# A change to a kernel

A Trainium2 kernel in raw Bass. Each change is traced through the code before it is run; then its result is given, and at the end why.

## The inputs

From the reference program:

~~~python
D_MODEL = 1024
BATCH = 1
SEQ = 128
DEPTH = 2
DEC_BATCH = 1
DEC_SEQ = 128
PAST_LEN = 128
GRID_W = 64
ROPE_THETA = 10000.0
NORM_EPS = 1e-6
Q_BLOCK = 128
RET_HEADS = 4
RET_QK_DIM = 64
RET_V_DIM = 64
RET_CHUNK = 128
DIFF_HEADS = 4
DIFF_QK_DIM = 32
DIFF_V_DIM = 2 * DIFF_QK_DIM
MLA_HEADS = 8
MLA_Q_LORA = 256
MLA_KV_LORA = 128
MLA_NOPE_DIM = 64
MLA_ROPE_DIM = 32
MLA_V_DIM = 64
RET_QK_W = RET_HEADS * RET_QK_DIM
RET_V_W = RET_HEADS * RET_V_DIM
DIFF_QK_W = DIFF_HEADS * 2 * DIFF_QK_DIM
DIFF_V_W = DIFF_HEADS * DIFF_V_DIM
MLA_V_W = MLA_HEADS * MLA_V_DIM
MIX_W = RET_V_W + DIFF_V_W + MLA_V_W
IN_SPLITS = (RET_QK_W, RET_QK_W, RET_V_W, RET_V_W, DIFF_QK_W, DIFF_QK_W, DIFF_V_W, MLA_Q_LORA, MLA_KV_LORA, MLA_ROPE_DIM)
IN_W = sum(IN_SPLITS)
N_EXPERTS = 64
TOP_K = 6
N_GROUPS = 8
TOPK_GROUPS = 4
EXPERT_FF = 256
SHARED_FF = 256
ROUTED_SCALE = 2.5
EXPERT_BLOCK = 128
kernel_name = 'hybrid_ret_diff_mla_moe_dit_step'
~~~

The reference program's inputs, by name, type and shape:

~~~text
x_prompt: float32 [1, 128, 1024]
x_sample: float32 [1, 128, 1024]
cache_diff_k: float32 [1, 2, 4, 128, 64]
cache_diff_v: float32 [1, 2, 4, 128, 64]
cache_mla_ckv: float32 [1, 2, 128, 128]
cache_mla_kpe: float32 [1, 2, 128, 32]
state_ret_fwd: float32 [1, 2, 4, 64, 64]
state_ret_bwd: float32 [1, 2, 4, 64, 64]
c: float32 [1, 1024]
c_ctx: float32 [1024]
w_ada: float32 [2, 1024, 6144]
b_ada: float32 [2, 6144]
norm_mix: float32 [2, 1024]
norm_ffn: float32 [2, 1024]
norm_final: float32 [1024]
w_in: float32 [2, 1024, 2208]
ret_decay_fwd: float32 [2, 4]
ret_decay_bwd: float32 [2, 4]
diff_lambda: float32 [2, 4, 32]
diff_subln: float32 [2, 64]
mla_q_norm: float32 [2, 256]
mla_w_uq: float32 [2, 256, 768]
mla_kv_norm: float32 [2, 128]
mla_w_ukv: float32 [2, 128, 1024]
w_out: float32 [2, 1024, 1024]
router_w: float32 [2, 1024, 64]
router_bias: float32 [2, 64]
exp_w_gate: float32 [2, 64, 1024, 256]
exp_w_up: float32 [2, 64, 1024, 256]
exp_w_down: float32 [2, 64, 256, 1024]
sh_w_gate: float32 [2, 1024, 256]
sh_w_up: float32 [2, 1024, 256]
sh_w_down: float32 [2, 256, 1024]
~~~

## The kernel

This version passes the check below. Parts that the changes do not touch are left out, as marked.

~~~python
import math
from contextlib import ExitStack
import numpy as np
import concourse.bass as bass
from concourse import mybir
F32 = mybir.dt.float32
BF16 = mybir.dt.bfloat16
I32 = mybir.dt.int32
U32 = mybir.dt.uint32
ALU = mybir.AluOpType
ACT = mybir.ActivationFunctionType
AX = mybir.AxisListType
P = 128
D = 1024
NC_ = D // P
G = 2
T = G * P
DEPTH = 2
EPS = 1e-6
GRID_W = 64
ROPE_THETA = 10000.0
RET_H, RET_D = 4, 64
DIF_H, DIF_D, DIF_V = 4, 32, 64
MLA_H, MLA_N, MLA_R, MLA_V = 8, 64, 32, 64
MLA_QK = MLA_N + MLA_R
Q_LORA, KV_LORA = 256, 128
IN_W = 2208
E = 64
GROUPS = 8
TOP_G, TOP_K = 4, 6
FF = 256
ROUTED_SCALE = 2.5
FIXED = 4
TURNS = 10
QUAD_CAP, PAIR_CAP = 32, 64
ROUNDS = 2 + 2 * TURNS
PER_TURN = 6
UP_TURN, DOWN_TURN = 1, 2
ARENA = 18816
TAKEN, NEVER = 3.0e38, -3.0e38
def quad_at(m):
    return FIXED + PER_TURN * m
def pair_at(m):
    return FIXED + PER_TURN * m + 4
CONSTS = ["ident", "ones", "cols", "rot_d", "cos_d", "sin_d", "fwd", "bwd", "before", "iota",
          "order"]
EARLY = 3
SMALL_W = G * NC_ + DEPTH * 6 * NC_ + 4 * NC_
EARLY_W = EARLY * P + SMALL_W
CO = {n: P * i + (SMALL_W if i >= EARLY else 0) for i, n in enumerate(CONSTS)}
COL = {"i+1": 0, "C-i": 1, "C-1-i": 2, "i": 3, "eps": 4, "sel": 5, "first": 13, "sum": 14, "cap": 16}
FIRST_W = len(CONSTS) * P + SMALL_W
ROWS_TO = 4 * 512 + DEPTH * (64 + 64 + KV_LORA + Q_LORA + 128 + 8)
LATE_W = ROWS_TO + P + 2 * MLA_R
def angles(dim):
    i = np.arange(P)
    freqs = ROPE_THETA ** (-np.arange(0, dim // 2, 2, dtype=np.float32) / (dim // 2))
    ar = (i // GRID_W)[:, None] * freqs[None, :].astype(np.float32)
    ac = (i % GRID_W)[:, None] * freqs[None, :].astype(np.float32)
    return np.concatenate([ar, ar, ac, ac], axis=-1).astype(np.float32)
def latent_tables():
    ang = angles(MLA_R)
    sign = np.repeat(np.array([-1.0, 1.0, -1.0, 1.0], np.float32), MLA_R // 4)
    cos, sin = np.cos(ang), np.sin(ang) * sign
    rows = np.zeros((P, P), np.float32)
    rows[MLA_N:MLA_QK], rows[MLA_QK:] = cos.T, sin.T
    return np.concatenate([rows, cos, sin], axis=1)
def shape_constants():
    AT = {n: k for k, n in enumerate(CONSTS)}
# ... lines 70 to 108 left out
ADA_AT = [{"P3": [4, 5], "P4": [6], "UQ": [7], "M": [8, 9], "P0a": [10], "P0b": [11], "P1a": [12, 13], "P1b": [14, 15]},
          {"P3": [17], "P4": [18], "UQ": [19], "M": [20], "P0a": [21], "P0b": [22], "P1b": [23]}]
ADA_NORM = {2: 16}
ADA_BY = [4, 6]
THIRD = 2048
LOADED_EARLY = [(("w_in", 0, 2), ("chunks", 0, 2)), (("w_in", 0, 3), ("chunks", 0, 2)), (("mla", 0, 0), ("ada", 0, 6)),
# ... lines 115 to 117 left out
    def ada(l, *places):
        out.extend(("ada", n // 12, n % 12) for at in places for n in ADA_AT[l].get(at, []))
# ... lines 120 to 139 left out
def load_order(used):
    out = list(used)
    for piece, ahead_of in LOADED_EARLY:
        out.remove(piece)
        out.insert(out.index(ahead_of), piece)
    return out
def trunk(nc, t, out):
    ctx = ExitStack()
    with ctx:
        def sb(name, shape, dt=F32):
            return ctx.enter_context(nc.sbuf_tensor(name, shape, dt))
        def sem(name):
            return ctx.enter_context(nc.semaphore(name))
        RING = 4
# ... lines 154 to 158 left out
        xn, hT = xh[:, 0], xh[:, 1]
# ... lines 160 to 182 left out
        small = sb("small", [P, 512])
# ... lines 184 to 187 left out
        def carve(n, name=None):
            at[0] += n
            assert at[0] <= ARENA, at[0]
            return arena[:, at[0] - n:at[0]]
        def split(ap, *sizes):
            o, parts = 0, []
            for n in sizes:
                parts.append(ap[:, o:o + n])
                o += n
            return parts
# ... lines 198 to 220 left out
        shift_sum = arena[:, G * NC_ * E:G * NC_ * E + G * E]
# ... lines 222 to 275 left out
        PS = ctx.enter_context(nc.psum_tensor("PS", [P, 8, 512], F32))
        def C(name, w=P, parts=P):
            return cst[0:parts, CO[name]:CO[name] + w]
        def col(name, w=1):
            o = CO["cols"] + COL[name]
            return cst[:, o:o + w]
        ident = C("ident")
        def r_bias(l):
            return rows[:, l, 0:64]
        def r_subln(l):
            return rows[:, l, 64:128]
        def r_kvn(l):
            return rows[:, l, 128:128 + KV_LORA]
        def r_qn(l):
            return rows[:, l, 256:256 + Q_LORA]
        def r_lam(l):
            return rows[:, l, 512:640]
        def r_dec(l):
            return rows[:, l, 640:648]
        def bc(ap, axis, n):
            u = ap.unsqueeze(axis)
            s = list(u.shape)
            s[axis] = n
            return u.to_broadcast(s)
        names = """const_in x_in small_in gain_in router_in router_done weights_used store_done
            gate_done up_done down_done sh_down order_ready sh_dn_in fixed_dn_in last_fixed_in
            quad_gate_in quad_up_in quad_dn_in pair_gate_in pair_up_in pair_dn_in
            cond_ready caches_placed
            tables_in chunk_r chunk_sel chunk_amp ada_r ada_sel ada_mod
            sq_ready sq_summed ss_ready std_ready rstd_ready rstd_spread xn_ready h_a h_d amp_ready
            proj qk_ready rv_ready dq_ready dk_ready cq_raw latent_std cqn_ready ckvn_ready
            decay_args decay_exps
# ... lines 308 to 317 left out
        S = {n: sem(n) for n in names}
# ... lines 319 to 347 left out
        UQ, UKV = 2 * MLA_H * P, MLA_H * (MLA_N + MLA_V)
        def w_ada_view(it):
            _, l, q = it
            third, quarter = divmod(q, 4)
            return t["w_ada"][l].rearrange("(p c) n -> p c n", c=NC_)[:, 2 * quarter:2 * quarter + 2,
                                                                      third * THIRD:(third + 1) * THIRD]
# ... lines 354 to 356 left out
        def ada_here(step, l, *places):
            for at in places:
                for n in ADA_AT[l].get(at, []):
                    step(n)
        PIECE_AT = {2: 1, 3: 2, 0: 3, 1: 4}
        def projected(eng, l, k, part):
            if part == 0:
                eng.wait_ge(S["proj"], 4 * l + PIECE_AT[k])
            else:
                eng.wait_ge(S["weights_used"], number[("w_in", l, k)] + 1)
        STEPS = (((0, 1), (2, 3), (4, 5), (6,), (7,)), ((0, 1), (2, 3), (4, 5), (6, 7)))
        def steps_of(k):
            return STEPS[(k + 1) % 2]
        def x_steps(k):
            return sum(len(steps_of(i)) for i in range(1, k + 1))
        SECOND_D = 3
        def h_d_count(k, c):
            return (k // 2) * (NC_ + SECOND_D) + (k % 2) * NC_ + (min(c + 1, SECOND_D) if k % 2 else c + 1)
        def k_bank(h):
            return 1 + h % 3
        def value_bank(l, g):
            return (2 if l == 0 else 4) + g
        def v_bank(k):
            return (5, 4, 6)[k]
        def wo_bank(c):
            return (0, 0, 1, 1, 3, 3, 6, 7)[c]
        UNITS = 6
        NEG_MAX, SUM, MAX, INV_SUM = range(4)
        def maps_of(i):
            return 8 if i % 3 == 0 else 4
        def unit_bank(i):
            return 2 * (i % 2)
        def unit_scale(i):
            return (DIF_D if i < 3 else MLA_QK) ** -0.5
        def map_at(i, j):
            w = 8 * P // maps_of(i)
            return PS[:, unit_bank(i) + j % 2, j // 2 * w:j // 2 * w + w]
        def unit_small(i, what):
            o = 340 + 16 * what + 8 * (i % 2)
            return small[:, o:o + maps_of(i)]
        def chain(eng, own):
            count = [0]
            def link(ins):
                count[0] += 1
                ins.then_inc(own, 1)
                eng.wait_ge(own, count[0])
            told = {}
            def settle(name):
                told[name] = told.get(name, 0) + 1
                eng.wait_ge(S[name], told[name])
            return link, settle
        def over_flag(eng, l):
            eng.wait_ge(S["flag_ready"], l + 1)
            return eng.value_load(flag_i[0:1, l:l + 1], min_val=0, max_val=1)
        BEFORE = 1
        OW = 2
        GATHERED, UPPED, TURNED, DOWNED, PE_STEPS = BEFORE + 1, BEFORE + 3, BEFORE + 4, BEFORE + 5, 6
        def expert_in(sp, l, at):
            return sp.value_load(order_i[0:1, l, at], min_val=0, max_val=E - 1)
# ... lines 416 to 433 left out
        def _(sp):
            def gate_or_up(l, x, half):
                return t[f"exp_w_{('gate', 'up')[half]}"][l, bass.ds(x, 1)].rearrange("e (p c) n -> (e p) (c n)", c=NC_)
            def down(l, x):
                return t["exp_w_down"][l, bass.ds(x, 1)].rearrange("e (p j) n -> (e p) (j n)", j=2)
            def gu_block(j, l, half):
                if j == RING:
                    return (fifth_gate, fifth_up)[half]
                if j == RING - 1 and half == 1:
                    return fourth_up
                return gu[:, expert_slot[l][j], half * NC_ * FF:(half + 1) * NC_ * FF]
            def dn_block(j):
                return (dn[:, j] if j < RING - 1 else (fourth_dn, fifth_dn)[j - RING + 1]).rearrange("p j n -> p (j n)")
            def load_fixed(j, l):
                slot = expert_slot[l][j]
                for half in range(2):
                    sp.dma_start(gu_block(j, l, half), gate_or_up(l, j, half)).then_inc(gu_loaded[slot], 16)
            def load_fixed_dn(j, l):
                sp.dma_start(dn_block(j if j < RING - 1 else RING), down(l, j)).then_inc(S["fixed_dn_in"], 16)
            def load_quad(j, l, x, part):
                if part == 2:
                    sp.dma_start(dn_block(j), down(l, x)).then_inc(S["quad_dn_in"], 16)
                else:
                    sp.dma_start(gu_block(j, l, part), gate_or_up(l, x, part)
                                 ).then_inc(S["quad_up_in" if part else "quad_gate_in"], 16)
            def load_pair(j, l, x, part):
                if part == 2:
                    sp.dma_start(dn_block(j), down(l, x)).then_inc(S["pair_dn_in"], 16)
                else:
                    sp.dma_start(gu_block(j, l, part), gate_or_up(l, x, part)
                                 ).then_inc(S["pair_up_in" if part else "pair_gate_in"], 16)
            sp.dma_start(xT[:, :, :].rearrange("p c t -> p (c t)"), t["packed_x"]).then_inc(S["x_in"], 16)
            sp.dma_start(cst[:, 0:EARLY_W], t["packed_first"][:, 0:EARLY_W]).then_inc(S["const_in"], 16)
            for l in range(DEPTH):
# ... lines 468 to 547 left out
                load_pair(RING, l, xf, 2)
                def turn_loads(m, at, last=False):
                    xl = expert_in(sp, l, at(pair_at(0) + 1))
                    xs = [expert_in(sp, l, at(quad_at(1) + j)) for j in range(4)]
# ... lines 552 to 570 left out
                with sp.Fori(0, TURNS - 2) as m:
                    turn_loads(m, lambda x: bass.ds(m * PER_TURN + x, 1))
                m = TURNS - 2
                xf = turn_loads(m, lambda x: slice(m * PER_TURN + x, m * PER_TURN + x + 1), last=True)
                xl = expert_in(sp, l, slice(pair_at(TURNS - 1) + 1, pair_at(TURNS - 1) + 2))
                for part in range(3):
# ... lines 577 to 600 left out
        def _(act):
            link, settle = chain(act, S["act_own"])
            A = nc.scalar.activation
# ... lines 604 to 607 left out
            def ada(n):
                if n % 4 < 3:
                    return
                act.wait_ge(S["weights_used"], number[items_ada[n]] + 1)
                if n // 4 == 1:
                    act.wait_ge(S["chunk_sel"], 4)
                else:
                    act.wait_ge(S["ada_sel"], n // 4 - 1)
                A(rada[:, :], PS[:, 7, :], ACT.Copy).then_inc(S["ada_r"], 1)
                settle("ada_r")
            def norm(k):
                if k % 2:
                    A(small[:, 500:501], col("eps"), ACT.Sqrt)
                for b, cs in enumerate(steps_of(k)):
                    if k == 0:
                        act.wait_ge(S["x_in"], 16)
                    else:
                        act.wait_ge(S["x_bank"], x_steps(k - 1) + b + 1)
                    A(hT[:, cs[0]:cs[-1] + 1, :], xT[:, cs[0]:cs[-1] + 1, :], ACT.Square).then_inc(S["sq_ready"], len(cs))
                act.wait_ge(S["ss_ready"], k + 1)
                sums = (small[:, 0:G], PS[:, 5, 0:2 * G:2]) if k % 2 else (small[:, 0:T], PS[:, 5, 0:T])
                A(*sums, ACT.Sqrt, bias=col("eps"), scale=1.0 / D).then_inc(S["std_ready"], 1)
                if k in ADA_NORM:
                    ada(ADA_NORM[k])
                l, w = divmod(k, 2)
                if k > 0:
                    act.wait_ge(S["amp_ready"], k)
                if k % 2:
                    A(small[:, 501:502], col("eps"), ACT.Sigmoid)
                for c in range(NC_):
                    if k == 0 and c % 2 == 0:
                        act.wait_ge(S["weights_used"], number[("chunks", 0, c // 2)] + 1)
                        if c > 0:
                            act.wait_ge(S["chunk_sel"], c // 2)
                        A(rada[:, :], PS[:, 7, :], ACT.Copy).then_inc(S["chunk_r"], 1)
                        act.wait_ge(S["chunk_amp"], c // 2 + 1)
                    act.wait_ge(S["xn_ready"], NC_ * k + c + 1)
                    for g in range(2 if k % 2 and c >= SECOND_D else 1):
                        ins = A(hT[:, c, g * P:g * P + P], xn[:, c, g * P:g * P + P], ACT.Identity, scale=amp[:, w, c, g:g + 1],
                                bias=mod[:, l, 3 * w, c, g:g + 1])
                    ins.then_inc(S["h_a"], 1)
                    if k % 2 and c == SECOND_D - 1:
                        act.wait_ge(S["logits_ready"], l + 1)
                        A(score, score, ACT.Sigmoid).then_inc(S["sig_exp"], 1)
            for l in range(DEPTH):
                U0 = UNITS * l
                def exps(i):
                    act.wait_ge(S["nb_ready"], U0 + i + 1)
                    w = 8 * P // maps_of(i)
                    for j in range(maps_of(i)):
                        ins = A(prob[:, i % 2, j * w:j * w + w], map_at(i, j), ACT.Exp,
                                bias=unit_small(i, NEG_MAX)[:, j:j + 1], scale=unit_scale(i),
                                accum_out=unit_small(i, SUM)[:, j:j + 1])
                    ins.then_inc(S["exp_done"], 1)
                def turned_maps(i):
                    act.wait_ge(S["dt_turned"], 3 * l + i + 1)
                    A(probT[:, i % 2, 0:4], PS[:, unit_bank(i), :].rearrange("p (t q) -> p t q", t=4),
                      ACT.Copy).then_inc(S["dt_out"], 1)
                def odd_half(i):
                    act.wait_ge(S["pt_turned"], 2 * (3 * l + i - 2))
                    A(probT[:, i % 2, 4:8], PS[:, unit_bank(i) + 1, :].rearrange("p (t q) -> p t q", t=4),
                      ACT.Copy).then_inc(S["pt_odd"], 1)
                def store(dst, src):
                    act.dma_start(dst, src).then_inc(S["store_done"], 16)
                    stores.append(dst)
# ... lines 673 to 680 left out
                def values_and_latent(g):
                    projected(act, l, 3, g)
                    bank = value_bank(l, g)
                    link(A(squares, PS[:, bank, 256:512], ACT.Square, accum_out=small[:, 304 + g:305 + g]))
                    A(dv_tok[:, g], PS[:, bank, 0:256], ACT.Copy)
                    A(cqn[:, g], PS[:, bank, 256:512], ACT.Copy).then_inc(S["cq_raw"], 1)
# ... lines 687 to 716 left out
                def queries(b):
                    act.wait_ge(S["uq"], 4 * l + b + 1)
                    A(qmT[:, 2 * b:2 * b + 2, :], PS[:, 5 - b % 2, :].rearrange("p (h t) -> p h t", h=2),
                      ACT.Copy).then_inc(S["qm_ready"], 1)
# ... lines 721 to 764 left out
                def value_and_gate(g):
                    projected(act, l, 1, g)
                    A(v_tok[:, g], PS[:, 5 - g, 0:256], ACT.Copy)
                    A(rgate[:, g], PS[:, 5 - g, 256:512], ACT.Silu).then_inc(S["rv_ready"], 1)
# ... lines 769 to 794 left out
                def results(n):
                    half = slice(64 * n, 64 * n + 64)
                    return A(yy[:, :, half], PS[:, 7 - n, :].rearrange("p (t c) -> p c t", c=NC_), ACT.Copy)
# ... lines 798 to 803 left out
                A(shs, PS[:, 6, :].rearrange("p (j t) -> p j t", j=2), ACT.Silu).then_inc(S["sh_silu"], 1)
                def hidden_and_results(m, u, last=False):
                    act.wait_ge(S["up_done"], m * 2 + (r0 + u + 1))
                    A(sact, PS[:, 5, 0:FF], ACT.Silu).then_inc(S["silu_ready"], 1)
                    if not last:
                        act.wait_ge(S["gathered"], m * 4 + (2 * (g0 + u + 1) + 1))
                        A(xg[:, 0:4], PS[:, 4, :].rearrange("p (c t) -> p c t", c=4), ACT.Copy).then_inc(S["xg_a"], 1)
                    for n in range(2):
                        act.wait_ge(S["down_a" if n == 0 else "down_done"], m * 2 + (r0 + u + 1))
                        results(n).then_inc(S["y_out"], 1)
# ... lines 814 to 825 left out
                              ).then_inc(o["xg"], 1)
                            act.wait_ge(o["pe"], e * (PE_STEPS * OW) + (PE_STEPS * w + UPPED))
                            A(sact, PS[:, 5, 0:FF], ACT.Silu).then_inc(o["silu"], 1)
                            for n in range(2):
                                act.wait_ge(o["pe"], e * (PE_STEPS * OW) + (PE_STEPS * w + DOWNED + n))
                                results(n).then_inc(o["y"], 1)
                hidden_and_results(TURNS - 1, 3, last=True)
            A(small[:, 500:501], col("eps"), ACT.Sqrt)
            for b in range(4):
                half, g = divmod(b, 2)
                act.wait_ge(S["turned_y"], b + 1)
                A(hT[:, 2 * b:2 * b + 2, :].rearrange("p c t -> p (c t)"), PS[:, 4 + 2 * g + half, :], ACT.Square,
                  accum_out=small[:, 2 * g + half:2 * g + half + 1]).then_inc(S["sq_ready"], 1)
            act.wait_ge(S["y_ms"], 1)
            A(small[:, 6:8], small[:, 4:6], ACT.Sqrt, bias=col("eps"), scale=1.0 / D).then_inc(S["std_ready"], 1)
            act.wait_ge(S["rstd_ready"], DEPTH + 1)
            act.wait_ge(S["y_gained"], 1)
            A(y_tok[:, 0], y_gained, ACT.Copy, scale=small[:, 6:7]).then_inc(S["y_prompt"], 1)
            settle("y_prompt")
            act.dma_start(out["y_prompt"][0], y_tok[:, 0]).then_inc(S["store_done"], 16)
            act.wait_ge(S["store_done"], 16 * (stores_in_layer * DEPTH + 2))
        @block.vector
        def _(v):
            link, settle = chain(v, S["dve_own"])
            tt, ts, stt = v.tensor_tensor, v.tensor_scalar, v.scalar_tensor_tensor
            v.wait_ge(S["x_in"], 16)
            v.wait_ge(S["const_in"], 16)
            def ada(third):
                la, q = divmod(third, 3)
                v.wait_ge(S["ada_sel"], third)
                tt(mod[:, la, 2 * q:2 * q + 2], PS[:, 6, 0:32].rearrange("p (s c g) -> p s c g", s=2, g=G),
                   bc(b_ada[:, la, 2 * q:2 * q + 2], 3, G), ALU.add).then_inc(S["ada_mod"], 1)
                v.wait_ge(S["ada_mod"], third + 1)
            def ada_lag(l, *places):
                for at in places:
                    for n in ADA_AT[l].get(at, []):
                        if n % 4 == 0 and n not in ada_flushed:
                            ada(n // 4 - 1)
            def amplify(k):
                l, w = divmod(k, 2)
                v.wait_ge(S["ada_mod"], (1, 4, 4, 6)[k])
                if k >= 2:
                    v.wait_ge(S["h_a"], NC_ * (k - 1))
                stt(amp[:, w], mod[:, l, 3 * w + 1], 1.0, bc(gains[:, 2 * w + l], 2, G), ALU.add,
                    ALU.mult).then_inc(S["amp_ready"], 1)
                settle("amp_ready")
            def norm(k):
                v.wait_ge(S["std_ready"], k + 1)
                l, w = divmod(k, 2)
                if k % 2:
                    v.reciprocal(small[:, G:2 * G], small[:, 0:G]).then_inc(S["rstd_ready"], 1)
                    link(v.tensor_copy(shift_sum, PS[:, 2, 0:G * E]))
                    v.wait_ge(S["rstd_spread"], l + 1)
                    factors = PS[:, 5, T:2 * T]
                else:
                    link(v.reciprocal(small[:, 0:T], small[:, 0:T]))
                    factors = small[:, 0:T]
                def normed(c):
                    tt(xn[:, c], xT[:, c], factors, ALU.mult).then_inc(S["xn_ready"], 1)
                def modulated(c):
                    v.wait_ge(S["xn_ready"], NC_ * k + c + 1)
                    ts(hT[:, c, P:T], xn[:, c, P:T], amp[:, w, c, 1:2], mod[:, l, 3 * w, c, 1:2], ALU.mult,
                       ALU.add).then_inc(S["h_d"], 1)
                if k % 2:
                    normed(0)
                    for c in range(SECOND_D):
                        normed(c + 1)
                        modulated(c)
                    v.wait_ge(S["router_done"], l + 1)
                    for g in range(G):
                        ins = stt(score[:, g], PS[:, 4, g * E:g * E + E], small[:, G + g:G + g + 1],
                                  shift_sum[:, g * E:g * E + E], ALU.mult, ALU.add)
                    ins.then_inc(S["logits_ready"], 1)
                    for c in range(SECOND_D + 1, NC_):
                        normed(c)
                    return
                if k == 0:
                    for c in range(NC_):
                        normed(c)
                else:
                    normed(0)
                for c in range(NC_):
                    if k == 0 and c % 2 == 0:
                        v.wait_ge(S["chunk_sel"], c // 2 + 1)
                        ins = tt(mod[:, 0, 0:2, c:c + 2], PS[:, 6, 0:8].rearrange("p (s c g) -> p s c g", s=2, g=G),
                                 bc(b_ada[:, 0, 0:2, c:c + 2], 3, G), ALU.add)
                        if c < NC_ - 2:
                            link(ins)
                        else:
                            ins.then_inc(S["ada_mod"], 1)
                            v.wait_ge(S["ada_mod"], 1)
                        stt(amp[:, 0, c:c + 2], mod[:, 0, 1, c:c + 2], 1.0, bc(gains[:, 0, c:c + 2], 2, G), ALU.add,
                            ALU.mult).then_inc(S["chunk_amp"], 1)
                        settle("chunk_amp")
                    if k > 0 and c + 1 < NC_:
                        normed(c + 1)
                    modulated(c)
            def lam_init_of(l):
                return 0.8 - 0.6 * math.exp(-0.3 * l)
            for l in range(DEPTH):
                lam_init = lam_init_of(l)
                U0 = UNITS * l
                def negated_max(i):
                    v.wait_ge(S["s_ready"], U0 + i + 1)
                    n = maps_of(i)
                    at = unit_bank(i)
                    link(v.tensor_reduce(unit_small(i, MAX).rearrange("p (s b) -> p b s", b=2),
                                         PS[:, at:at + 2, :].rearrange("p b (s k) -> p b s k", s=n // 2), AX.X, ALU.max))
                    ts(unit_small(i, NEG_MAX), unit_small(i, MAX), -unit_scale(i), None, ALU.mult
                       ).then_inc(S["nb_ready"], 1)
                    settle("nb_ready")
                def even_half(i):
                    v.wait_ge(S["pt_turned"], 2 * (3 * l + i - 3) + 1)
                    v.tensor_copy(probT[:, i % 2, 0:4], PS[:, unit_bank(i), :].rearrange("p (t q) -> p t q", t=4)
                                  ).then_inc(S["pt_even"], 1)
                    settle("pt_even")
                def scaled(i):
                    n = maps_of(i)
                    v.wait_ge(S["exp_done"], U0 + i + 1)
                    link(v.reciprocal(unit_small(i, INV_SUM), unit_small(i, SUM)))
                    maps = prob[:, i % 2].rearrange("p (j k) -> p j k", j=n)
                    tt(maps, maps, bc(unit_small(i, INV_SUM), 2, 8 * P // n), ALU.mult).then_inc(S["p_scaled"], 1)
                    settle("p_scaled")
                def latent_results(i):
                    v.wait_ge(S["pv_done"], U0 + i + 1)
                    n = maps_of(i) // 2
                    at, tokens = (2 if i == 5 else 0), (slice(0, P) if i == 3 else slice(P, T))
                    v.tensor_copy(latent_T[:, at:at + n, tokens], PS[:, unit_bank(i), 0:P * n].rearrange("p (k t) -> p k t", k=n)
                                  ).then_inc(S["o_done"], 1)
                    settle("o_done")
                def combined(i):
                    n = maps_of(i)
                    w = 8 * P // n
                    v.wait_ge(S["exp_done"], U0 + i + 1)
                    sums, inv, factor = unit_small(i, SUM), unit_small(i, INV_SUM), unit_small(i, MAX)[:, 0:n // 2]
                    link(v.reciprocal(inv, sums))
                    link(tt(factor, sums[:, 0:n:2], inv[:, 1:n:2], ALU.mult))
                    link(ts(factor, factor, nlam[:, l:l + 1], None, ALU.mult))
                    maps = prob[:, i % 2].rearrange("p (j k) -> p j k", j=n)
# ... lines 965 to 1130 left out
                link(tt(shift_rt[:, 1], router, bc(mod[:, l, 3, :, 1], 2, E), ALU.mult))
                v.tensor_reduce(shift_sum.rearrange("p (g e) -> p g e", g=G), shift_rt.rearrange("p g c e -> p g e c"), AX.X,
                                ALU.add).then_inc(S["router_scaled"], 1)
                v.wait_ge(S["store_done"], 16 * stores_in_layer * (l + 1))
                v.wait_ge(S["ada_mod"], ADA_BY[l])
                def add_squares(cs, last=False):
                    v.wait_ge(S["sq_ready"], NC_ * (2 * l + 1) + cs[-1] + 1)
                    for c in cs:
                        if c > 0:
                            ins = tt(hT[:, 0], hT[:, 0], hT[:, c], ALU.add)
                            if last:
                                ins.then_inc(S["sq_summed"], 1)
                            else:
                                link(ins)
# ... lines 1145 to 1167 left out
                def take_top(src, k, dst):
                    for g in range(G):
                        last = v.max(top8[:, g], src[:, g])
                    link(last)
                    link(v.memset(top8[:, :, k:8], NEVER))
                    for g in range(G):
                        last = v.match_replace(dst[:, g], top8[:, g], src[:, g], TAKEN)
                    link(last)
# ... lines 1176 to 1196 left out
                def iota_of(n):
                    return bc(bc(cst[:, CO["iota"]:CO["iota"] + P // n], 1, n), 1, G)
                def columns(x, n, at):
                    return bc(x.rearrange("p e g -> p (e g)")[:, at].rearrange("p (e g) -> p g e", g=G), 3, P // n)
                def fixed_columns(x, n, at):
                    return bc(x[:, :, at:at + n], 3, P // n)
                def one_hot(b, n, at, fixed=False):
                    return tt(onehot[b].rearrange("p g (e s) -> p g e s", e=n), iota_of(n),
                              fixed_columns(posu, n, at) if fixed else columns(pos, n, at), ALU.is_equal)
                def gate_it(b, n, at, fixed=False):
                    return tt(gated.rearrange("p g (e s) -> p g e s", e=n),
                              onehot[b].rearrange("p g (e s) -> p g e s", e=n),
                              fixed_columns(score, n, at) if fixed else columns(wgt, n, at), ALU.mult)
# ... lines 1210 to 1232 left out
                def these(n, at):
                    return slice(G * at, G * (at + n))
                def turned_out():
                    return v.tensor_copy(turned_back, PS[:, 6, :])
                def hidden_and_choice(m, u, gate_next, choose_after, shared=False):
                    b = u % 2
                    v.wait_ge(S["silu_ready"], m * 2 + (r0 + u + 1))
# ... lines 1240 to 1245 left out
                    turned_out().then_inc(S["turn_out"], 1)
                    if gate_next is not None:
                        v.wait_ge(S["sel_ready"], m * 2 + (s0_ + u + 2))
                        gate_it(1 - b, *gate_next).then_inc(S["gated_ready"], 1)
                    if choose_after is not None:
                        one_hot(b, *choose_after).then_inc(S["sel_ready"], 1)
                    if gate_next is not None:
                        v.wait_ge(S["gathered"], m * 4 + (2 * (g0 + u + 1) + 2))
                        v.tensor_copy(xg[:, 4:8], PS[:, 4, :].rearrange("p (c t) -> p c t", c=4)).then_inc(S["xg_b"], 1)
# ... lines 1255 to 1294 left out
                                  mod[:, l, 5, c, g:g + 1], xT[:, c, tk], ALU.mult, ALU.add)
                    if c % 2:
                        ins.then_inc(S["x_bank"], 1)
                        settle("x_bank")
            def by_token(g):
                return PS[:, 4 + 2 * g:6 + 2 * g, :].rearrange("p b n -> p (b n)").rearrange("p (c t) -> p t c", c=NC_)
            gain = final_gain.rearrange("p (t c) -> p t c", c=NC_)
            v.wait_ge(S["gain_in"], 16)
            v.wait_ge(S["turned_y"], 4)
            v.wait_ge(S["sq_ready"], 2 * DEPTH * NC_ + 3)
            tt(y_gained.rearrange("p (t c) -> p t c", c=NC_), by_token(0), gain, ALU.mult).then_inc(S["y_gained"], 1)
            v.wait_ge(S["sq_ready"], 2 * DEPTH * NC_ + 4)
            tt(small[:, 4:6], small[:, 0:4:2], small[:, 1:4:2], ALU.add).then_inc(S["y_ms"], 1)
            v.wait_ge(S["std_ready"], 2 * DEPTH + 1)
            v.reciprocal(small[:, 6:8], small[:, 6:8]).then_inc(S["rstd_ready"], 1)
            v.wait_ge(S["rstd_ready"], DEPTH + 1)
            stt(y_tok[:, 1].rearrange("p (t c) -> p t c", c=NC_), by_token(1), small[:, 7:8], gain, ALU.mult,
                ALU.mult).then_inc(S["y_sample"], 1)
        @block.tensor
        def _(pe):
            mmul = pe.matmul
            def turn(dst, src, parts=P):
                return pe.transpose(dst, src, ident[0:parts, 0:parts])
            pe.wait_ge(S["const_in"], 16)
            def piece(it):
                pe.wait_ge(gu_loaded[item_slot[it]], loaded_at[it])
                return gu[:, item_slot[it], :]
            def ada_select(third):
                pe.wait_ge(S["ada_r"], third)
                pe.wait_ge(S["ada_mod"], third)
                for c in range(4):
                    ins = mmul(PS[:, 6, 0:32].rearrange("p (j c g) -> p c j g", j=4, c=4)[:, c], rada[:, c * P:c * P + P],
                               col("sel", 8), start=True, stop=True)
                ins.then_inc(S["ada_sel"], 1)
            def ada(n, flush=False):
                w = piece(items_ada[n])
                third, quarter = divmod(n, 4)
                if quarter == 0:
                    if third == 1:
                        pe.wait_ge(S["chunk_r"], NC_ // 2)
                    else:
                        pe.wait_ge(S["ada_r"], third - 1)
                wv = w.rearrange("p (c n) -> p c n", c=2)
                for c in range(2):
                    for j in range(4):
                        ins = mmul(PS[32 * j:32 * j + 32, 7, :], condw[:, 2 * quarter + c, :], wv[:, c, 512 * j:512 * j + 512],
                                   start=(quarter == 0 and c == 0), stop=(quarter == 3 and c == 1))
                ins.then_inc(S["weights_used"], 1)
                if quarter == 0 and n not in ada_flushed:
                    ada_select(third - 1)
                if flush:
                    ada_select(third)
            def fill(n, bank=7):
                for _ in range(n):
                    mmul(PS[:, bank, :], ident, cst[:, 0:512], start=True, stop=True)
            def norm(k):
                if k % 2 == 0:
                    for c in range(NC_):
                        if any(c == cs[0] for cs in steps_of(k)):
                            pe.wait_ge(S["sq_ready"], NC_ * k + [cs[-1] for cs in steps_of(k) if c == cs[0]][0] + 1)
                        ins = mmul(PS[:, 5, 0:T], C("ones"), hT[:, c], start=(c == 0), stop=(c == NC_ - 1))
                    ins.then_inc(S["ss_ready"], 1)
                    if k in ADA_NORM:
                        ada(ADA_NORM[k])
                    return
                l = k // 2
                def routed(cs):
                    for c in cs:
                        pe.wait_ge(S["x_bank"], x_steps(2 * l) + [c in step for step in STEPS[0]].index(True) + 1)
                        for g in range(G):
                            ins = mmul(PS[:, 4, g * E:g * E + E], xT[:, c, g * P:g * P + P], scaled_rt[:, g, c],
                                       start=(c == 0 and g == 0), stop=(c == NC_ - 1), skip_group_check=True)
                    return ins
                pe.wait_ge(S["x_bank"], x_steps(2 * l) + 1)
                pe.wait_ge(S["router_scaled"], l + 1)
                mmul(PS[:, 2, 0:G * E], C("ones"), shift_sum, start=True, stop=True)
                routed(range(4))
                pe.wait_ge(S["sq_summed"], l + 1)
                for g in range(G):
                    ins = mmul(PS[:, 5, 2 * g:2 * g + 2], hT[:, 0, g * P:g * P + P], C("ones", 2), start=True, stop=True)
                ins.then_inc(S["ss_ready"], 1)
                routed(range(4, 6))
                pe.wait_ge(S["rstd_ready"], l + 1)
                for g in range(G):
                    ins = mmul(PS[:, 5, T + g * P:T + g * P + P], small[:, G + g:G + g + 1].to_broadcast([P, P]), ident,
                               start=True, stop=True)
                ins.then_inc(S["rstd_spread"], 1)
                routed(range(6, NC_)).then_inc(S["router_done"], 1)
            def project(bank, o, lhs, rhs, fresh=None):
                for k in range(NC_):
                    if fresh is not None:
                        pe.wait_ge(S["h_a"], NC_ * fresh + k + 1)
                        pe.wait_ge(S["h_d"], h_d_count(fresh, k))
                    ins = mmul(PS[0:lhs(k).shape[-1], bank, o:o + rhs(k).shape[-1]], lhs(k), rhs(k), start=(k == 0),
                               stop=(k == NC_ - 1))
                return ins
            for l in range(DEPTH):
                norm(2 * l)
                def tok(g):
                    return lambda k: hT[:, k, g * P:g * P + P]
                def wcol(w, a, n, width=512):
                    wv = w[:, 0:NC_ * width].rearrange("p (c n) -> p c n", c=NC_)
                    return lambda k: wv[:, k, a:a + n]
                def all_tok(k):
                    return hT[:, k, :]
                U0 = UNITS * l
                def differential_scores(i, half):
# ... lines 1402 to 1414 left out
                def latent_scores(i):
                    pe.wait_ge(S["o_done"], U0 + i - 1)
                    tokens = slice(0, P) if i == 3 else slice(P, T)
                    ks = slice(0, 1) if i == 3 else slice(1, 3)
                    parts = MLA_QK if i == 3 else P
                    if i > 3:
                        pe.wait_ge(S["q_roped"], 2 * l + i - 3)
                    for j in range(maps_of(i)):
                        h = j + (4 if i == 5 else 0)
                        ins = mmul(map_at(i, j), qmT[0:parts, h, tokens],
                                   kmT[0:parts, h, ks].rearrange("p k t -> p (k t)"), start=True, stop=True)
                    ins.then_inc(S["s_ready"], 1)
# ... lines 1427 to 1464 left out
                if l == 0:
                    pe.wait_ge(S["cond_ready"], 1)
                    def chunks(i):
                        w = piece(("chunks", 0, i)).rearrange("p (c n) -> p c n", c=NC_)
                        if i > 0:
                            pe.wait_ge(S["chunk_r"], i)
                        for k in range(NC_):
                            j = k % 4
                            ins = mmul(PS[32 * j:32 * j + 32, 7, :], condw[:, k, :], w[:, k], start=(k < 4), stop=(k >= 4))
                        ins.then_inc(S["weights_used"], 1)
                    def chunks_select(i):
                        pe.wait_ge(S["chunk_r"], i + 1)
                        if i > 0:
                            pe.wait_ge(S["chunk_amp"], i)
                        for n in range(4):
                            ins = mmul(PS[:, 6, 2 * n:2 * n + 2], rada[:, n * P:n * P + P], col("sum", 2), start=True, stop=True)
                        ins.then_inc(S["chunk_sel"], 1)
                    def fresh(k):
                        pe.wait_ge(S["h_a"], k + 1)
                        pe.wait_ge(S["h_d"], k + 1)
                    def queries_and_keys(ks, told=False):
                        w = piece(("w_in", 0, 2))
                        for b in range(2) if told else (None,):
                            for k in ks:
                                fresh(k)
                                for o in range(4) if b is None else (2 * b, 2 * b + 1):
                                    ins = mmul(PS[:, 4 + o // 2, (o % 2) * T:(o % 2) * T + T], wcol(w, 128 * o, 128)(k), all_tok(k),
                                               start=(k == 0 and o % 2 == 0), stop=(k == NC_ - 1), skip_group_check=True)
                            if told:
                                ins.then_inc(S["weights_used"] if b else S["proj"], 1)
                    def values_and_latent(ks, told=False):
                        w = piece(("w_in", 0, 3))
                        for both in (((0,), (1,)) if told else ((0, 1),)):
                            for k in ks:
                                fresh(k)
                                for g in both:
                                    ins = mmul(PS[:, value_bank(0, g), :], tok(g)(k), wcol(w, 0, 512)(k), start=(k == 0),
                                               stop=(k == NC_ - 1))
                            if told:
                                ins.then_inc(S["weights_used"] if 1 in both else S["proj"], 1)
# ... lines 1505 to 1582 left out
                def queries(b):
                    if b == 0:
                        pe.wait_ge(S["cqT_ready"], l + 1)
                    elif b == 1:
                        pe.wait_ge(S["ckvT_ready"], l + 1)
                    else:
                        pe.wait_ge(S["qm_ready"], 4 * l + b - 1)
                    for h in (2 * b, 2 * b + 1):
                        for k in range(2):
                            ins = mmul(PS[:, 5 - b % 2, (h % 2) * T:(h % 2) * T + T],
                                       w_uq[:, k, P * h:P * h + P], cqT[:, k], start=(k == 0), stop=(k == 1))
                    ins.then_inc(S["uq"], 1)
# ... lines 1595 to 1665 left out
                def turn_mix(b, bank):
                    for k in (2 * b, 2 * b + 1):
                        for g in range(G):
                            ins = turn(PS[:, bank, ((k % 2) * 2 + g) * P:((k % 2) * 2 + g + 1) * P],
                                       mix[:, g, k * P:k * P + P])
                    ins.then_inc(S["t_mix"], 1)
# ... lines 1672 to 1680 left out
                def project_out(c, ks, first, last):
                    for k in ks:
                        ins = mmul(PS[:, wo_bank(c), (c % 2) * T:(c % 2) * T + T], wo[k // 4][:, k % 4, c],
                                   mixT[:, k] if k < 4 else latent_T[:, k - 4],
                                   start=(first and k == ks[0] and c in (0, 2, 4, 6, 7)), stop=(last and k == ks[-1]),
                                   skip_group_check=True)
                        if c == NC_ - 1 and k == 7:
                            ins.then_inc(S["weights_used"], 1)
                    return ins
# ... lines 1690 to 1692 left out
                pe.wait_ge(S["mixT_a"], l + 1)
                project_out(0, others, True, False)
                project_out(1, others, True, False)
                ada_select(ADA_BY[l] - 1)
                project_out(2, others, True, False)
                for c in range(2):
                    turn(PS[:, 2, c * P:c * P + P], kT[:, c, 0:P])
                for c in range(2):
                    ins = turn(PS[:, 2, (2 + c) * P:(3 + c) * P], dkT[:, c, 0])
                ins.then_inc(S["t_k"], 1)
                project_out(3, others, True, False)
                pe.wait_ge(S["ktok_ready"], l + 1)
                for d in range(2):
# ... lines 1706 to 1710 left out
                turn_mix(0, 5)
                project_out(4, others, True, False)
                pe.wait_ge(S["mixT_d"], l + 1)
                for c in range(NC_):
                    if c < 5:
                        ins = project_out(c, theirs, False, True)
                    else:
                        if c == 6:
# ... lines 1719 to 1726 left out
                def shared_part(bank, u, j, ks, first=None):
                    for k in ks:
                        ins = mmul(PS[:, bank, j * T:j * T + T], w[:, u, k, j], hT[:, k, :],
                                   start=(k == 0 if first is None else first), stop=(k == NC_ - 1), skip_group_check=True)
                    return ins
                for c in range(NC_):
# ... lines 1733 to 1764 left out
                def gather(b, half):
                    for c in range(4 * half, 4 * half + 4):
                        for g in range(G):
                            ins = mmul(PS[:, 4, (c % 4) * P:(c % 4) * P + P], h_tok[:, g, c], onehot[b][:, g],
                                       start=(g == 0), stop=(g == 1))
                    return ins
                def scatter(told=None, first=False, cs=range(NC_)):
                    for c in cs:
                        ins = mmul(PS[:, c // 2, (c % 2) * T:(c % 2) * T + T], yy[:, c], selT,
                                   start=(first and c % 2 == 0), stop=False, skip_group_check=True)
                        if told is not None and c % 2:
                            ins.then_inc(told, 1)
                    return ins
                def turn_pair(gated):
                    for j in range(2):
                        turn(PS[:, 6, j * P:j * P + P], hh.rearrange("p (t j) -> p j t", j=2)[:, j])
                    for g in range(G):
                        ins = turn(PS[:, 6, (2 + g) * P:(3 + g) * P], gated[:, g])
                    return ins
# ... lines 1784 to 1793 left out
                def shared_up():
                    for j in range(2):
                        ins = shared_part(7, 1, j, range(NC_))
                    ins.then_inc(S["weights_used"], 1)
                def shared_down():
                    pe.wait_ge(S["sh_dn_in"], 16 * (l + 1))
                    pe.wait_ge(S["sh_h"], l + 1)
                    wd = dn[:, RING - 1].rearrange("p j (c t) -> p j c t", c=NC_)
                    for c in range(NC_):
                        for j in range(2):
                            ins = mmul(PS[:, c // 2, (c % 2) * T:(c % 2) * T + T], wd[:, j, c], shh[:, j], start=False,
                                       stop=False, skip_group_check=True)
                    ins.then_inc(S["sh_down"], 1)
                def block_of(x):
                    return x.rearrange("p (k n) -> p k n", k=NC_)
                def gate_up(j):
                    whole = gu[:, expert_slot[l][j], :]
                    return block_of(whole[:, 0:NC_ * FF]), block_of(whole[:, NC_ * FF:2 * NC_ * FF])
                def expert_round(m, u, gus, dns, gates_in, ups_in, downs_in, last=False, between=None):
                    b, w = u % 2, P // len(gus)
                    pe.wait_ge(S["xg_b"], m * 2 + (g0 + u + 1))
# ... lines 1815 to 1862 left out
                def quad(m):
                    expert_round(m, 2, quad_gus, quad_dns, [(S["quad_gate_in"], m * 64 + 64 * t0)],
                                 [(S["quad_up_in"], m * 64 + 64 * t0)], (S["quad_dn_in"], m * 64 + 64 * t0))
                def pair(m, last=False, between=None):
                    expert_round(m, 3, ((block_of(fifth_gate), block_of(fifth_up)), own[0]), (fifth_dn, dn[:, 0]),
                                 [(S["pair_gate_in"], m * 32 + 32 * t0)], [(S["pair_up_in"], m * 32 + 32 * t0)],
                                 (S["pair_dn_in"], m * 32 + 32 * t0), last=last, between=between)
# ... lines 1870 to 1917 left out
_OUTS = [("y_prompt", (1, P, D)), ("y_sample", (1, P, D)), ("diff_k", (1, DEPTH, DIF_H, P, 2 * DIF_D)),
# ... lines 1919 to 1921 left out
PACKED = ("x_prompt", "x_sample", "c_ctx", "c", "b_ada", "norm_mix", "norm_ffn", "cache_diff_k", "cache_diff_v",
# ... lines 1923 to 1925 left out
    def by_partition(a):
        a = a.reshape(-1, P, NC_)
        return a.transpose(1, 0, 2).reshape(P, -1)
# ... lines 1929 to 1955 left out
def kernel(**inputs):
# ... lines 1957 to 1960 left out
    for name, value in laid_out(inputs).items():
        a = np.ascontiguousarray(value)
        arrays[f"in_{name}"] = a
        t[name] = nc.dram_tensor(f"in_{name}", a.shape, mybir.dt.from_np(a.dtype), kind="ExternalInput").ap()
    for name, shape in _OUTS:
        out[name] = nc.dram_tensor(f"out_{name}", shape, F32, kind="ExternalOutput").ap()
# ... lines 1967 to 1970 left out
~~~

## The check

Each version is built for the chip and then run in the instruction-level simulator with its race detector on. The run must end, and the outputs must be finite and agree with the reference within bounds. A version can fail by a data race, a semaphore race, a deadlock, NaN or inf, wrong values, a read of memory that it has not written, or a refusal by the build. The simulator fills memory that was never written with NaN and refuses most reads of bytes that still belong to an earlier tile.

## Change 1, to the kernel above

~~~diff
--- before.py
+++ after.py
@@ -625,7 +625,7 @@
                         act.wait_ge(S["x_bank"], x_steps(k - 1) + b + 1)
                     A(hT[:, cs[0]:cs[-1] + 1, :], xT[:, cs[0]:cs[-1] + 1, :], ACT.Square).then_inc(S["sq_ready"], len(cs))
                 act.wait_ge(S["ss_ready"], k + 1)
-                sums = (small[:, 0:G], PS[:, 5, 0:2 * G:2]) if k % 2 else (small[:, 0:T], PS[:, 5, 0:T])
+                sums = (small[:, 0:G], PS[:, 5, 0:2 * G:2]) if k > 0 else (small[:, 0:T], PS[:, 5, 0:T])
                 A(*sums, ACT.Sqrt, bias=col("eps"), scale=1.0 / D).then_inc(S["std_ready"], 1)
                 if k in ADA_NORM:
                     ada(ADA_NORM[k])
@@ -838,7 +838,7 @@
                   accum_out=small[:, 2 * g + half:2 * g + half + 1]).then_inc(S["sq_ready"], 1)
             act.wait_ge(S["y_ms"], 1)
             A(small[:, 6:8], small[:, 4:6], ACT.Sqrt, bias=col("eps"), scale=1.0 / D).then_inc(S["std_ready"], 1)
-            act.wait_ge(S["rstd_ready"], DEPTH + 1)
+            act.wait_ge(S["rstd_ready"], 2 * DEPTH)
             act.wait_ge(S["y_gained"], 1)
             A(y_tok[:, 0], y_gained, ACT.Copy, scale=small[:, 6:7]).then_inc(S["y_prompt"], 1)
             settle("y_prompt")
@@ -872,10 +872,11 @@
             def norm(k):
                 v.wait_ge(S["std_ready"], k + 1)
                 l, w = divmod(k, 2)
-                if k % 2:
+                if k > 0:
                     v.reciprocal(small[:, G:2 * G], small[:, 0:G]).then_inc(S["rstd_ready"], 1)
-                    link(v.tensor_copy(shift_sum, PS[:, 2, 0:G * E]))
-                    v.wait_ge(S["rstd_spread"], l + 1)
+                    if k % 2:
+                        link(v.tensor_copy(shift_sum, PS[:, 2, 0:G * E]))
+                    v.wait_ge(S["rstd_spread"], k)
                     factors = PS[:, 5, T:2 * T]
                 else:
                     link(v.reciprocal(small[:, 0:T], small[:, 0:T]))
@@ -1326,7 +1327,7 @@
                     ins = mmul(PS[:, 6, 0:32].rearrange("p (j c g) -> p c j g", j=4, c=4)[:, c], rada[:, c * P:c * P + P],
                                col("sel", 8), start=True, stop=True)
                 ins.then_inc(S["ada_sel"], 1)
-            def ada(n, flush=False):
+            def ada(n, flush=False, between=None):
                 w = piece(items_ada[n])
                 third, quarter = divmod(n, 4)
                 if quarter == 0:
@@ -1339,6 +1340,8 @@
                     for j in range(4):
                         ins = mmul(PS[32 * j:32 * j + 32, 7, :], condw[:, 2 * quarter + c, :], wv[:, c, 512 * j:512 * j + 512],
                                    start=(quarter == 0 and c == 0), stop=(quarter == 3 and c == 1))
+                    if c == 0 and between is not None:
+                        between()
                 ins.then_inc(S["weights_used"], 1)
                 if quarter == 0 and n not in ada_flushed:
                     ada_select(third - 1)
@@ -1347,15 +1350,26 @@
             def fill(n, bank=7):
                 for _ in range(n):
                     mmul(PS[:, bank, :], ident, cst[:, 0:512], start=True, stop=True)
+            def spread(k):
+                pe.wait_ge(S["rstd_ready"], k)
+                for g in range(G):
+                    ins = mmul(PS[:, 5, T + g * P:T + g * P + P], small[:, G + g:G + g + 1].to_broadcast([P, P]), ident,
+                               start=True, stop=True)
+                ins.then_inc(S["rstd_spread"], 1)
             def norm(k):
                 if k % 2 == 0:
                     for c in range(NC_):
                         if any(c == cs[0] for cs in steps_of(k)):
                             pe.wait_ge(S["sq_ready"], NC_ * k + [cs[-1] for cs in steps_of(k) if c == cs[0]][0] + 1)
-                        ins = mmul(PS[:, 5, 0:T], C("ones"), hT[:, c], start=(c == 0), stop=(c == NC_ - 1))
+                        if k == 0:
+                            ins = mmul(PS[:, 5, 0:T], C("ones"), hT[:, c], start=(c == 0), stop=(c == NC_ - 1))
+                        else:
+                            for g in range(G):
+                                ins = mmul(PS[:, 5, 2 * g:2 * g + 2], hT[:, c, g * P:g * P + P], C("ones", 2),
+                                           start=(c == 0 and g == 0), stop=(c == NC_ - 1), skip_group_check=True)
                     ins.then_inc(S["ss_ready"], 1)
-                    if k in ADA_NORM:
-                        ada(ADA_NORM[k])
+                    if k > 0:
+                        ada(ADA_NORM[k], between=lambda: spread(k))
                     return
                 l = k // 2
                 def routed(cs):
@@ -1374,11 +1388,7 @@
                     ins = mmul(PS[:, 5, 2 * g:2 * g + 2], hT[:, 0, g * P:g * P + P], C("ones", 2), start=True, stop=True)
                 ins.then_inc(S["ss_ready"], 1)
                 routed(range(4, 6))
-                pe.wait_ge(S["rstd_ready"], l + 1)
-                for g in range(G):
-                    ins = mmul(PS[:, 5, T + g * P:T + g * P + P], small[:, G + g:G + g + 1].to_broadcast([P, P]), ident,
-                               start=True, stop=True)
-                ins.then_inc(S["rstd_spread"], 1)
+                spread(k)
                 routed(range(6, NC_)).then_inc(S["router_done"], 1)
             def project(bank, o, lhs, rhs, fresh=None):
                 for k in range(NC_):
~~~

### Trace

1. The hunks, in order.
- Act `norm(k)`: for k = 2 the Sqrt now reads `PS[:, 5, 0:4:2]` and writes `small[:, 0:2]`, in place of 256 columns.
- Act tail: the wait on `rstd_ready` goes from `DEPTH + 1` = 3 to `2 * DEPTH` = 4.
- Vector `norm(k)`: k = 2 takes the reciprocal into `small[:, 2:4]`, increments `rstd_ready`, waits `rstd_spread >= k`, and uses `PS[:, 5, 256:512]` as `factors`. The `shift_sum` copy stays on odd k.
- PE `ada`: a `between` callback after the c = 0 matmuls into bank 7.
- PE `spread(k)`: new helper, waits `rstd_ready >= k`, writes bank 5 columns 256:512, increments `rstd_spread`.
- PE even `norm`: for k = 2, sums by token into bank 5 columns 0:4, then `ada(16, between=spread)`.
- PE odd `norm`: the inline block is replaced by `spread(k)`.

2. Sums on the PE at k = 2. The first matmul (c = 0, g = 0) has `start=True` on `PS[:, 5, 0:2]`, and c = 0, g = 1 writes columns 2:4 with `start=False`. Could g = 1 add to stale data? The Trainium skill's PSUM page says that the first flag clears the written-bits of the whole 2 KiB bank on the written quadrants. The output has 128 partitions, so columns 2:4 are clear and g = 1 overwrites. At c = 1..7 both groups add. No second start falls in the bank before c = 7. The stationary operand `hT[:, c, g*P:g*P+P]` is [128, 128] and the moving one is `C("ones", 2)`, so each output is [128 tokens, 2], the sum over 128 features, twice. Reading `0:4:2` gives one sum per g. The shapes agree with `small[:, 0:2]`.

3. The chain at k = 2. PE increments `ss_ready` for the third time (one per norm: k = 0, 1, 2). Act waits `ss_ready >= 3`, runs Sqrt, increments `std_ready` to 3. Vector waits `std_ready >= 3` and takes the reciprocal into `small[:, 2:4]`. Counts of `rstd_ready`: k = 0 gives none, since it takes the else branch; k = 1 gives 1; k = 2 gives 2; k = 3 gives 3. `spread(1)`, `spread(2)`, `spread(3)` wait 1, 2, 3. `rstd_spread` becomes 1, 2, 3 and Vector waits 1, 2, 3. These agree.

4. Can `ada(16, between=...)` deadlock? For n = 16, third = 4 and quarter = 0, so PE waits `ada_r >= 3` before the c = 0 matmuls. Act does the third `ada_r` copy for third index 3, and PE's `ada_select(ADA_BY[0] - 1)` = `ada_select(3)` in layer 0 already waited `ada_r >= 3`. That is met. Act's own `ada(16)` returns at once because `16 % 4 < 3`. The `spread(2)` wait needs Vector's reciprocal, which needs Act's Sqrt, which needs only `ss_ready` = 3, already issued ahead of `ada`. No cycle in these lines. The piece is loaded by the same stream as before.

5. Does `spread` inside `ada` spoil the open accumulation? The group of `ada` lies in bank 7, and `spread` starts in bank 5. The start clears only bank 5. The sums in bank 5 columns 0:4 have been read by Act before `rstd_ready` can reach 2. The bank 7 group resumes at c = 1 with its bits intact.

6. New readers of bank 5: Vector's `normed(c)` at k = 2 reads `PS[:, 5, 256:512]` for c = 0..7. Which PE writes of bank 5 can meet that? In layer 1 `value_bank(1, g)` is 4 + g, so piece 3 for g = 1 writes bank 5. `PIECE_AT` has piece 2 first. By `project`, piece 2 with `fresh` waits on `h_a` and `h_d` for chunk 7, and `h_d` for chunk 7 comes after `modulated(7)`, which follows every `normed`. If piece 2 is complete before piece 3 starts, bank 5 is free. The calls and the banks of piece 2 in layer 1 are in left-out lines, so that part cannot be settled here.

7. The scratch `small`. Act's write of `small[:, 0:2]` at k = 2 follows Vector's k = 1 reciprocal, since PE's `rstd_spread` and all of layer 0 stand between. Vector's write of `small[:, 2:4]` follows its own k = 1 score instructions and PE's `spread(1)`, on which it waited. Reads of `small[:, 2:4]` by `spread(2)` are behind `rstd_ready >= 2`. Vector's `factors` operand is one PSUM input beside `xT` in SBUF, which is legal. At k = 2 `normed(0)` follows `v.wait_ge(S["rstd_spread"], 2)`, so its data is ordered.

8. Skipping `link(v.tensor_copy(shift_sum, ...))` at k = 2: the `link` counter is kept by the chain in build order, so its expected values still follow. On odd k the line is unchanged, and the PE write of bank 2 still precedes `ss_ready`.

9. All waits on `rstd_ready`, now that one increment was added. Users: PE `spread` (1, 2, 3), Act tail, Vector tail. Act tail: `act.wait_ge(S["rstd_ready"], 2 * DEPTH)` = 4, met only by the final reciprocal, which is the fourth. Ordered for `small[:, 6:7]`.
Vector tail, untouched by any hunk:
`v.reciprocal(small[:, 6:8], small[:, 6:8]).then_inc(S["rstd_ready"], 1)`
`v.wait_ge(S["rstd_ready"], DEPTH + 1)`
then `stt(y_tok[:, 1]..., by_token(1), small[:, 7:8], gain, ...)`.
Before the change the increments were k = 1, k = 3 and the tail, so 3 meant the tail reciprocal had completed. Now 3 is reached at k = 3 in layer 1, well before. The wait passes at once and the fourth increment is not awaited.

10. Is anything else between the reciprocal and the `stt`? No `link`, no `settle`, no other wait stands there. The reciprocal writes `small[:, 7]` and the next Vector instruction reads it as a per-partition scalar. The Trainium skill's VectorE page states that the pipeline drain does not make a read-after-write on that engine safe, and that a [P,1] statistic used as the next instruction's scalar was read stale in every trial. So this pair is unordered on every schedule.

11. Does the same slip exist for `std_ready`? Norms k = 0..3 give 4 increments and the tail gives the fifth; Vector waits `2 * DEPTH + 1` = 5. Unchanged and right. `rstd_spread` has no tail user.

12. Weighing. Deadlock is not seen, since every target is reachable. The layer 1 bank 5 overlap is possible but rests on unseen lines. The tail wait of 3 against a needed 4 is certain: reciprocal and `stt` race on `small[:, 7:8]`. The forecast is that the race detector reports this write and read of SBUF on the Vector engine.

Verdict before the run: it fails with a data race (chance of passing: 4 in 100).

### Result

The version failed with a data race.

~~~text
RaceCondition: Single-core race (core 0)
READ(small) without proper synchronization with prior op WRITE(small) which is DVE instruction #711, but this READ is only synchronized with DVE instructions through #710.
Prior Instruction I-3226 : DVE Reciprocal wait:S[std_ready]>=5 out=[dt.float32@small_set+6:[[512, 128], [1, 2]]] in=[dt.float32@small_set+6:[[512, 128], [1, 2]]]  update:S[rstd_ready]++1
Current Instruction I-3228 : DVE TensorScalarPtr wait:S[rstd_ready]>=3 out=[dt.float32@arena_set+1024:[[18816, 128], [1, 1024]]] in=[dt.float32@PS_set+3072:[[4096, 128], [1, 128], [128, 8]], dt.float32@small_set+7:[[512, 128], [1, 1]], dt.float32@arena_set+2048:[[18816, 128], [1, 1024]]] op0=AluOpType.mult reverse0=False op1=AluOpType.mult reverse1=False apply_transpose=False is_tensor_scalar_addr=False is_scalar_tensor_tensor=True is_tensor_tensor_scan=False negate_second_output=False  update:S[y_sample]++1
~~~

## Trying a fix

Step 9 found this fault. The message's write is DVE #711, the tail reciprocal, whose increment of rstd_ready is the fourth; the read of small+7 waits only for 3, DEPTH + 1, which norm 3 already supplied. The Vector tail needs the count 2 * DEPTH that Act's tail received.

~~~diff
--- before.py
+++ after.py
@@ -1309,5 +1309,5 @@
             v.wait_ge(S["std_ready"], 2 * DEPTH + 1)
             v.reciprocal(small[:, 6:8], small[:, 6:8]).then_inc(S["rstd_ready"], 1)
-            v.wait_ge(S["rstd_ready"], DEPTH + 1)
+            v.wait_ge(S["rstd_ready"], 2 * DEPTH)
             stt(y_tok[:, 1].rearrange("p (t c) -> p t c", c=NC_), by_token(1), small[:, 7:8], gain, ALU.mult,
                 ALU.mult).then_inc(S["y_sample"], 1)
~~~

The increments of rstd_ready are norms 1, 2 and 3 and the tail, so a wait for 4 is met only when the tail reciprocal has completed, and it is reachable. No other printed wait keeps the old count. What remains is a fault that the first one hid: the layer 1 use of bank 5 rests on left-out lines. The run reached the tail before stopping, which makes that less likely. Chance of passing: 90 in 100.

The patched version passed the check.

The pass confirms that `2 * DEPTH` closes the race and that the doubt over bank 5 in layer 1 raises no fault in the simulator; the patched version was not run on a chip. The patch cures the fault. The wait names just the tail reciprocal's own increment, so it adds no order beyond what the `stt` needs, and change 1 stays whole. The printed lines show no other place to mend.

## Why change 1 failed

The message reports the unordered read, and the Trainium skill's VectorE page gives the rule that decides the case: the drain does not order a same-engine read-after-write, and a [P,1] statistic taken as the next operation's scalar was measured stale. Before the change k = 2 did not increment `rstd_ready`, so the tail reciprocal was the third increment and `DEPTH + 1` awaited exactly it. After it, norm 3 already supplies that count. Without the order a chip could scale `y_sample` by an old value (not run).

The trace in hindsight. The forecast of the trace was right. Steps 9 and 10 decided it: the recount against a tail wait that no hunk touched, and the exact pair of instructions. Step 11's count of 5 for `std_ready` holds too. Step 6 left the layer 1 reuse of bank 5 open because it rested on left-out lines. The patched version has the same bank 5 code, so its pass settles that doubt for the simulator; on a chip it is not run.

To carry over. When a change adds an increment to a cumulative semaphore, recount every later wait on that semaphore, on each engine and after the loops, including the wait of the engine that increments it.
